# A change to a kernel

A Trainium2 kernel in raw Bass. Each change is traced through the code before it is run; then its result is given, and at the end why.

## The inputs

From the reference program:

~~~python
D_MODEL = 1024
BATCH = 1
SEQ = 512
DEPTH = 2
HEAD_DIM = 64
MEM_LEN = 256
NORM_EPS = 1e-6
Q_BLOCK = 128
NEG_INF = -1e30
FORCE_SCORE = 1e9
NSA_HEADS = 8
NSA_KV_HEADS = 2
NSA_GROUP = NSA_HEADS // NSA_KV_HEADS
NSA_CMP_LEN = 32
NSA_CMP_STRIDE = 16
NSA_SEL_LEN = 64
NSA_TOP_N = 8
NSA_WINDOW = 512
NSA_Q_BLOCK = 64
SWA_HEADS = 8
SWA_KV_HEADS = 2
SWA_GROUP = SWA_HEADS // SWA_KV_HEADS
SWA_WINDOW = 128
MLA_HEADS = 8
MLA_Q_RANK = 256
MLA_KV_RANK = 128
MLA_NOPE_DIM = 64
MLA_ROPE_DIM = 32
MLA_V_DIM = 64
ROPE_THETA = 10000.0
FOX_HEADS = 8
XA_HEADS = 4
N_BRANCH = 4
BRANCH_WIDTH = 512
D_FF = ((8 * D_MODEL + 3 * 256 - 1) // (3 * 256)) * 256
NSA_Q_COLS = NSA_HEADS * HEAD_DIM
NSA_KV_COLS = NSA_KV_HEADS * HEAD_DIM
SWA_Q_COLS = SWA_HEADS * HEAD_DIM
SWA_KV_COLS = SWA_KV_HEADS * HEAD_DIM
FOX_COLS = FOX_HEADS * HEAD_DIM
IN_COLS = sum(IN_SPLITS)
kernel_name = "hybrid_nsa_swa_mla_fox_gated_trunk"
~~~

The reference program's inputs, by name, type and shape:

~~~text
x: float32 [1, 512, 1024]
mem: float32 [1, 256, 1024]
positions: int32 [1, 512]
mix_norm_pre: float32 [2, 1024]
w_in: float32 [2, 1024, 4032]
nsa_cmp_w: float32 [2, 2, 32, 64, 64]
nsa_cmp_pe: float32 [2, 2, 32, 64]
swa_sinks: float32 [2, 8]
mla_q_norm: float32 [2, 256]
mla_w_q_up: float32 [2, 256, 768]
mla_kv_norm: float32 [2, 128]
mla_w_kv_up: float32 [2, 128, 1024]
fox_f_bias: float32 [2, 8]
w_branch: float32 [2, 4, 512, 1024]
w_gate: float32 [2, 4, 1024, 1024]
w_out: float32 [2, 1024, 1024]
mix_norm_post: float32 [2, 1024]
xa_norm_pre: float32 [2, 1024]
xa_mem_norm: float32 [2, 1024]
xa_w_q: float32 [2, 1024, 256]
xa_w_kv: float32 [2, 1024, 512]
xa_w_o: float32 [2, 256, 1024]
xa_norm_post: float32 [2, 1024]
ffn_norm_pre: float32 [2, 1024]
ffn_w_in: float32 [2, 1024, 5632]
ffn_w_out: float32 [2, 2816, 1024]
ffn_norm_post: float32 [2, 1024]
~~~

## The kernel

This version passes the check below. Parts that the changes do not touch are left out, as marked.

~~~python
import math
from contextlib import ExitStack
import concourse.bass as bass
import numpy as np
from concourse import mybir
from concourse.alu_op_type import AluOpType as ALU
F32 = mybir.dt.float32
F32R = mybir.dt.float32r
I32 = mybir.dt.int32
ACT = mybir.ActivationFunctionType
P = 128
S = 512
NT = S // P
D = 1024
KT = D // P
L = 2
M = 256
MT = M // P
EPS = 1e-6
HD = 64
H = 8
KVH = 2
XH = 4
CMP_LEN, CMP_STRIDE = 32, 16
NC = (S - CMP_LEN) // CMP_STRIDE + 1
NCP = NC + 1
WINDOW = 128
ROT = 32
QR, KVR = 256, 128
BW = 512
NB = 4
FF = ((8 * D + 3 * 256 - 1) // (3 * 256)) * 256
FK = FF // P
BIG = 1e30
NO_SINK = 3e38
CREDIT = 2
RING = 4
# ... lines 38 to 40 left out
R_F, R_G, R_R = 0, 32, 64
R_END = R_R + ROT
TURNED = slice(R_R, P)
def offsets(parts):
    at, out = 0, {}
    for name, n in parts:
        out[name] = at
        at += n
    return out, at
UNITS = [("misc", 1), ("nsa", 10), ("gate0", 8), ("swa", 6), ("br0", 4), ("gate1", 8), ("mla", 3), ("br1", 4),
         ("qup", 2), ("kvup", 2), ("gate2", 8), ("br2", 4), ("fox", 12), ("gate3", 8), ("br3", 4), ("wout", 8),
         ("xq", 2), ("xkv", 4), ("xo", 2), ("ffin", 2 * FK), ("ffout", 3 * KT)]
UB, NU = offsets(UNITS)
CHUNKS = [("misc", 1), ("nsa", 10), ("cmp", 2), ("gate0", 8), ("swa", 6), ("br0", 8), ("gate1", 8), ("mla", 3),
          ("br1", 8), ("qup", 8), ("kvup", 8), ("gate2", 8), ("br2", 8), ("fox", 12), ("gate3", 8), ("br3", 8),
          ("wout", 8), ("xq", 2), ("xkv", 4), ("xo", 8), ("ffin", 2 * FK), ("ffout", KT)]
CB, NCH = offsets(CHUNKS)
PASSES = [("cmp", 8), ("sel", 8), ("win", 8), ("swa", 8), ("mla", 8), ("fox", 8), ("xa", XH)]
HB, NHD = offsets(PASSES)
TURNS = [("v_cmp", 1), ("cmp", 32), ("v_sel", 1), ("sel", 32), ("v_win", 1), ("win", 32),
         ("v_swa", 1), ("swa", 32), ("v_mla", 4), ("mla", 32), ("v_fox", 4), ("fox", 32), ("v_xa", 2), ("xa", 16)]
TB, NTN = offsets(TURNS)
ITEMS = [("cmp", 4), ("sel", 4), ("win", 4), ("swa", 4), ("mla", 8), ("fox", 4), ("xa", 2)]
IB, NIT = offsets(ITEMS)
OUTS = [("nsa", 4), ("swa", 8), ("mla", 8), ("fox", 8), ("xa", XH)]
OB, NOUT = offsets(OUTS)
GROUPED = [("cmp", 1), ("sel", 1), ("win", 1), ("swa", 1)]
KGB, NKG = offsets(GROUPED)
NORMS = [("mix_pre", KT), ("mlaq", 2), ("mlakv", 1), ("mix_post", KT), ("xa_pre", KT), ("xa_post", KT),
         ("ffn_pre", KT), ("ffn_post", KT)]
SQB, NSQ = offsets(NORMS)
NB_OF = {name: i for i, (name, _) in enumerate(NORMS)}
NNORM = len(NORMS)
SPLITS = [("mix_pre", KT), ("mlaq", 2), ("mlakv", 1), ("merged", KT), ("xa_pre", KT), ("mem", KT), ("ffn_pre", KT),
          ("ffa", FK)]
SPB, NSP = offsets(SPLITS)
SPLIT_INS = [("mix_pre", KT), ("mlaq", 2), ("mlakv", 1), ("xa_pre", KT), ("mem", KT), ("ffn_pre", KT)]
SIB, NSI = offsets(SPLIT_INS)
assert NU % 2 == 0 and NCH % 2 == 0 and NTN % 2 == 0 and NHD % 2 == 0, (NU, NCH, NTN, NHD)
GAINS = [("mix_pre", KT), ("mix_post", KT), ("xa_pre", KT), ("mem", KT), ("xa_post", KT), ("ffn_pre", KT),
         ("ffn_post", KT), ("mlaq", QR // P), ("mlakv", KVR // P)]
GB, NG = offsets(GAINS)
PARTS = [("cmp", 2), ("br0", 4), ("br1", 4), ("qup", 6), ("kvup", 6), ("br2", 4), ("br3", 4), ("xo", 6)]
PTB, NPT = offsets(PARTS)
NMG = (NB - 1) * KT
RESIDS = [("mix_post", KT), ("xa_post", KT), ("ffn_post", KT)]
RB, NRS = offsets(RESIDS)
PJ_Q = 0
SWA_AT = [4, 5, 10, 15, 6, 7]
PJ_K = {"cmp": 4, "sel": 6, "win": 8, "swa": SWA_AT[4], "fox": 4, "xa": 2}
PJ_V = {"cmp": 5, "sel": 7, "win": 9, "swa": SWA_AT[5], "fox": 8, "xa": 4}
LATENT_AT = [8, 9, 11]
PJ_KV, PJ_N = 8, 16
TWO_PI = 2 * math.pi
MAGIC = 1.5 * 2.0 ** 23
def two_pi_parts():
    parts, rest = [], TWO_PI
    for _ in range(3):
        unit = 2.0 ** (math.floor(math.log2(rest)) - 6)
        parts.append(math.floor(rest / unit) * unit)
        rest -= parts[-1]
    return parts + [rest]
class Pass:
    def __init__(self, name, grouped=False, slopes=False, sink=False, gate=None, filler=(), heads=H):
        self.name, self.grouped, self.slopes, self.sink = name, grouped, slopes, sink
        self.gate, self.filler, self.heads = gate, filler, heads
        self.steps = NT * heads
        self.ahead = 12
        self.rate = -(-(24 * len(filler) - self.ahead) // self.steps) if filler else 0
    def done_at(self, n):
        return -(-(24 * (n + 1) - self.ahead) // self.rate) - 1
    def split_at(self, n):
        done = self.done_at(n - 1)
        return -1 if n == 0 else done + 1 + (2 - done) % 4 * (self.rate <= 6)
    def copied_at(self, n):
        done = self.done_at(n)
        return done + 1 + (3 - done) % 4 * (self.rate <= 6)
    def q_chunk(self, n):
        return SWA_AT[n] if self.name == "swa" else n
    def keys(self, i):
        if self.name == "cmp":
            return 0, NCP
        if self.name == "xa":
            return 0, M
        lo = max(i - 1, 0) if self.name == "swa" else 0
        return lo * P, (i + 1 - lo) * P
    def tiles(self, i):
        k0, w = self.keys(i)
        return (1, w) if w < P else (w // P, P)
    def slope(self, h):
        return 2.0 ** -(h + 1) if self.slopes else 1.0
    def item(self, h):
        if self.name == "mla":
            return h, h % 2, slice(0, P)
        return h // 2, (h // 2) % 2, slice(h % 2 * HD, (h % 2 + 1) * HD)
    def key_slot(self, h):
        return h // (H // KVH) if self.grouped else self.item(h)[1]
    def staged_at(self, n):
        span = self.steps // dict(ITEMS)[self.name]
        return 0 if n == 0 else 1 if n == 1 else span * (n - 1) + 2
def whole(name):
    return [(name, k) for k in range(dict(UNITS)[name])]
CMP = Pass("cmp", grouped=True, slopes=True, gate=0, filler=whole("gate0")[:5])
SEL = Pass("sel", grouped=True, slopes=True, gate=1, filler=whole("gate0")[5:] + whole("swa")[:2])
WIN = Pass("win", grouped=True, slopes=True, gate=2, filler=whole("swa")[2:])
SWA = Pass("swa", grouped=True, slopes=True, sink=True, filler=whole("gate1") + whole("mla"))
MLA = Pass("mla", filler=whole("gate2"))
FOX = Pass("fox", filler=whole("gate3"))
XA = Pass("xa", heads=XH)
def build(nc, x, mem, positions, mix_norm_pre, w_in, nsa_cmp_w, nsa_cmp_pe, swa_sinks, mla_q_norm, mla_w_q_up,
# ... lines 151 to 153 left out
    with ctx:
        def sb(name, shape, dt=F32, stack=ctx):
            return stack.enter_context(nc.sbuf_tensor(name, shape, dt))
        def sem(name):
            return ctx.enter_context(nc.semaphore(name))
# ... lines 159 to 198 left out
        x_spill = nc.dram_tensor("x_spill", (P, KT, S), F32, kind="Internal").ap()
        mem_hat = nc.dram_tensor("mem_hat", (P, KT, M), F32, kind="Internal").ap()
        acc = [ctx.enter_context(nc.psum_tensor(f"acc{k}", [P, S], F32)) for k in range(2)]
        scores = [ctx.enter_context(nc.psum_tensor(f"scores{k}", [P, S], F32)) for k in range(2)]
        turn = [ctx.enter_context(nc.psum_tensor(f"turn{k}", [P, S], F32)) for k in range(2)]
        o_acc = [ctx.enter_context(nc.psum_tensor(f"o_acc{k}", [P, S], F32)) for k in range(2)]
# ... lines 205 to 225 left out
            y_hi = sb("y_hi", [P, BW // P, S], F32R, st)
            y_lo = sb("y_lo", [P, BW // P, S], F32R, st)
            with ExitStack() as mix:
                proj = sb("proj", [P, PJ_N, S], F32, mix)
            with ExitStack() as cross:
                proj_x = sb("proj_x", [P, 6, S], F32, cross)
                m_hi = sb("m_hi", [P, KT, M], F32R, cross)
                m_lo = sb("m_lo", [P, KT, M], F32R, cross)
        with ExitStack() as st:
            a_hi = sb("a_hi", [P, FK, S], F32R, st)
            a_lo = sb("a_lo", [P, FK, S], F32R, st)
        wide_flat = wide[:, :, :].rearrange("p a b -> p (a b)")
        x_tok = wide_flat.rearrange("p (t d) -> p t d", t=NT)
        block_w = [wide_flat.rearrange("p (l e) -> p l e", l=CMP_LEN), block_wv]
        block_in = [proj[:, c:c + 2, :].rearrange("p a b -> p (a b)").rearrange("p (l c) -> p l c", l=CMP_LEN)
                    for c in (14, 12)]
        m_f32 = wide_flat[:, 0:KT * M].rearrange("p (k m) -> p k m", k=KT)
        y_nsa = proj[:, 11:15, :]
        vc_feat = proj[:, 10, 0:NCP]
        logit, cum, exp_neg, softplus = (proj[0:H, 12 + n, :] for n in range(4))
        diag = squares[:, 0, :]
        SUMS, RBC = scores[0], scores[1]
        w_raw = [sem(f"w_raw{k}") for k in range(2)]
        misc_raw = sem("misc_raw")
        turned_raw = sem("turned_raw")
        w_high = sem("w_high")
        w_ready = sem("w_ready")
        w_used = sem("w_used")
        part_ready = sem("part_ready")
        acc_free = [sem(f"acc_free{k}") for k in range(2)]
        q_high = sem("q_high")
        qk_ready = sem("qk_ready")
        kg_high = sem("kg_high")
        kg_low = sem("kg_low")
        scored = sem("scored")
        biased = sem("biased")
        exped = sem("exped")
        turned = sem("turned")
        turn_high = sem("turn_high")
        turn_ready = sem("turn_ready")
        applied = sem("applied")
        sink_added = sem("sink_added")
        inverted = sem("inverted")
        gated = sem("gated")
        divided = sem("divided")
        out_high = sem("out_high")
        nsa_out = sem("nsa_out")
        head_done = sem("head_done")
        squared = sem("squared")
# ... lines 275 to 320 left out
        def off(i):
            return i * (i + 1) // 2 * P
        def bias(ps, i):
            w = ps.keys(i)[1]
            if ps is CMP:
                return dist_cmp[:, i, :]
            if ps is SWA:
                return dist_swa[:, i, 0:w]
            if ps.slopes:
                return dist[:, off(i):off(i) + w]
            if ps is XA:
                return mask[:, 0:w]
            return mask[:, S - w:S]
        def raw_at(l, u, j):
            return l * (8 * NU) + j * 16 + 16 * (u // 2 + 1)
        def unit_at(l, u, j):
            return l * NU + 2 * j + u
        def free_at(l, c, q, j):
            return l * (NCH // 2) + q * j + (c // 2 + 1)
        def wait_apart(eng, signal, value):
            due = eng.to_reg(value)
            eng.wait_ge(s_const, 7)
            eng.wait_ge(signal, due)
        def wait_chunk_read(eng, l, name, c):
            c += CB[name]
            wait_apart(eng, acc_free[c % 2], free_at(l, c, 1, 0) + 1)
        def wait_chunk(eng, l, name, k, j, n):
            q = SHAPE[name.rstrip("0123")][0]
            if n == q - 1:
                eng.wait_ge(w_used, unit_at(l, UB[name] + k, j) + 3)
            else:
                eng.wait_ge(part_ready, l * NPT + (2 * (q - 1)) * j + (PTB[name] + k * (q - 1) + n + 1))
        def units(eng, name, body, first=0, count=None):
            n = (dict(UNITS)[name] if count is None else count)
            if n // 2 > 1:
                with eng.Fori(0, n // 2) as j:
                    body(first, j)
                    body(first + 1, j)
            elif n // 2 == 1:
                body(first, 0)
                body(first + 1, 0)
            if n % 2:
                body(first + n - 1, 0)
        SHAPE = {"misc": (1, KT, P), "nsa": (1, KT, P), "swa": (1, KT, P), "mla": (1, KT, P), "fox": (1, KT, P),
                 "gate": (1, KT, P), "br": (2, BW // P, P), "qup": (4, QR // P, P), "kvup": (4, KVR // P, P),
                 "wout": (1, KT, P), "xq": (1, KT, P), "xkv": (1, KT, P), "xo": (4, XH * HD // P, P),
                 "ffin": (1, KT, P)}
        FF_UNITS = [8, 8, FK - 16]
        block = ctx.enter_context(nc.Block())
        @block.sync
        def _(sp):
            sp.dma_start(x_tok, x[0].rearrange("(t p) d -> p t d", p=P)).then_inc(s_in, 16)
            sp.dma_start(mem_in[:, :, :], mem[0].rearrange("(t p) d -> p t d", p=P)).then_inc(s_in, 16)
            w_in_v = w_in.rearrange("l (k p) n -> l p k n", p=P)
            gate_v = w_gate.rearrange("l b (k p) n -> l b p k n", p=P)
# ... lines 376 to 383 left out
            ff_out_v = ffn_w_out.rearrange("l (k p) n -> l p k n", p=P)
            def slot(u, kts, cols):
                return w_f32[:, u % 2, 0:kts * cols].rearrange("p (k n) -> p k n", k=kts)
            def load(l, name, k, j, src, kts, cols):
                u = UB[name] + k
                sp.wait_ge(w_ready, unit_at(l, u, j) + 1)
                sp.dma_start(slot(u, kts, cols), src).then_inc(w_raw[u % 2], 16)
            sp.wait_ge(s_slot, 1)
            with sp.Fori(0, L) as l:
                u = UB["misc"]
                sp.wait_ge(w_ready, unit_at(l, u, 0) + 1)
                s3 = slot(u, KT, P)
                sp.dma_start(s3[:, :, R_R:R_END], w_in_v[l, :, :, C_MKR:C_FQ]).then_inc(w_raw[u % 2], 16)
                with nc.allow_non_contiguous_dma(reason="narrow projections"):
                    sp.dma_start(s3[:, :, R_F:R_F + H], w_in_v[l, :, :, C_FF:IN_COLS]).then_inc(misc_raw, 16)
                    sp.dma_start(s3[:, :, R_G:R_G + 3 * H], w_in_v[l, :, :, C_NG:C_SQ]).then_inc(misc_raw, 16)
                    for to, c in ((R_END, C_MKR + ROT // 2), (R_END + ROT // 2, C_MKR)):
                        sp.dma_start(s3[:, :, to:to + ROT // 2], w_in_v[l, :, :, c:c + ROT // 2]).then_inc(misc_raw, 16)
                def w_cols(view, name, c0):
                    def body(k, j):
                        load(l, name, k, j, view[:, :, bass.ds(c0 + k * P + j * (2 * P), P)], KT, P)
                    units(sp, name, body)
                def gate(b):
                    w_cols(gate_v[l, b], f"gate{b}", 0)
                def branch(b):
                    def body(k, j):
                        load(l, f"br{b}", k, j, branch_v[l, b, :, :, bass.ds(k * 256 + j * 512, 256)], BW // P, 256)
                    units(sp, f"br{b}", body)
                w_cols(w_in_v[l], "nsa", C_NQ)
                gate(0)
                w_cols(w_in_v[l], "swa", C_SQ)
                branch(0)
                gate(1)
                w_cols(w_in_v[l], "mla", C_MQ)
                branch(1)
                for k in range(2):
                    u = UB["qup"] + k
                    sp.wait_ge(w_ready, unit_at(l, u, 0) + 1)
                    heads = slot(u, QR // P, 4 * P).rearrange("p k (h c) -> p k h c", h=4)
                    cols = q_up_v[l, :, :, k * 4 * (HD + ROT):(k + 1) * 4 * (HD + ROT)].rearrange(
                        "p k (h c) -> p k h c", h=4)
                    with nc.allow_non_contiguous_dma(reason="rotary halves, exchanged"):
                        for kt in range(QR // P):
                            for to, c in ((HD + ROT, HD + ROT // 2), (HD + 3 * ROT // 2, HD)):
                                sp.dma_start(heads[:, kt, :, to:to + ROT // 2],
                                             cols[:, kt, :, c:c + ROT // 2]).then_inc(turned_raw, 16)
                        sp.dma_start(heads[:, 0, :, 0:HD + ROT], cols[:, 0, :, :]).then_inc(turned_raw, 16)
                        sp.dma_start(heads[:, 1, :, 0:HD + ROT], cols[:, 1, :, :]).then_inc(w_raw[u % 2], 16)
                units(sp, "kvup", lambda k, j: load(l, "kvup", k, j, kv_up_v[l, :, :, k * 512:(k + 1) * 512], 1, 512))
                gate(2)
                branch(2)
                w_cols(w_in_v[l], "fox", C_FQ)
                gate(3)
                branch(3)
                w_cols(out_v[l], "wout", 0)
                w_cols(xq_v[l], "xq", 0)
                w_cols(xkv_v[l], "xkv", 0)
                units(sp, "xo", lambda k, j: load(l, "xo", k, j, xo_v[l, :, :, k * 512:(k + 1) * 512], 2, 512))
                units(sp, "ffin", lambda k, j: load(l, "ffin", k, j, ff_in_v[l, :, :, bass.ds(k * FF + j * P, P)],
                                                    KT, P))
                with sp.Fori(0, KT // 2) as c:
                    for half in range(2):
                        k0 = 0
                        for n, kts in enumerate(FF_UNITS):
                            load(l, "ffout", 3 * half + n, 3 * c,
                                 ff_out_v[l, :, k0:k0 + kts, bass.ds(c * (2 * P) + half * P, P)], kts, P)
                            k0 += kts
            for t in range(NT):
                sp.wait_ge(s_act, KT + 2 * (t + 1))
                sp.dma_start(out[0].rearrange("(t p) d -> p t d", p=P)[:, t, :], x_tok[:, t, :]).then_inc(s_out, 16)
            sp.wait_ge(s_out, 16 * NT)
        @block.gpsimd
        def _(pool):
# ... lines 457 to 477 left out
            pool.memset(inv_row[:, 0:R_R], 0.0)
            for n in range(ROT // 2):
                f = float(np.float32(10000.0 ** (-n / (ROT // 2))))
                pool.memset(inv_row[:, R_R + n:R_R + n + 1], -f)
                pool.memset(inv_row[:, R_R + ROT // 2 + n:R_R + ROT // 2 + n + 1], f)
            pool.memset(ones[:, :], 1.0)
            pool.memset(half_neg[:, :], -0.5)
# ... lines 485 to 559 left out
        def _(act):
            def split_high_part(l, u, j):
                act.wait_ge(w_raw[u % 2], raw_at(l, u, j))
                act.wait_ge(w_used, unit_at(l, u, j) + 1)
                nc.scalar.activation(w_hi[:, u % 2, :], w_f32[:, u % 2, :], ACT.Copy).then_inc(w_high, 1)
            def next_unit(l, name, k, j):
                split_high_part(l, UB[name] + k + 1, j)
            def evac(l, name, k, j, n, out_ap, in_ap=None, func=ACT.Copy, scale=1.0):
                q = SHAPE[name.rstrip("0123")][0]
                c = CB[name] + k * q + n
                wait_chunk(act, l, name, k, j, n)
                src = acc[c % 2][0:out_ap.shape[0], 0:out_ap.shape[-1]]
                nc.scalar.activation(out_ap, src, func, scale=scale).then_inc(acc_free[c % 2], 1)
            def project(l, name, to, scale=1.0, table=None):
                q = SHAPE[name][0]
                def body(k, j):
                    next_unit(l, name, k, j)
                    for n in range(q):
                        by = scale if table is None else evac_scale[:, table, bass.ds(2 * j + k, 1)]
                        evac(l, name, k, j, n, to(k * q + n, 2 * q * j), scale=by)
                units(act, name, body)
            def square_chunk(l, name, c, src, scale=1.0):
                sq = l * NSQ + SQB[name] + c
                act.wait_ge(summed, sq + (2 if c == 0 else 1))
                if c == 0:
                    act.wait_ge(rbc_ready, l * NNORM + (NB_OF[name] + 1))
                nc.scalar.activation(squares[:, c % 2, :], src, ACT.Square, scale=scale).then_inc(squared, 1)
            def split_chunk(l, name, c, dst, src):
                act.wait_ge(split_in, l * NSI + (SIB[name] + c + 1))
                nc.scalar.activation(dst, src, ACT.Copy).then_inc(split_high, 1)
            def norm_split(l, name, before):
                act.wait_ge(w_used, unit_at(l, UB[before], 0) + 2)
                for c in range(KT):
                    split_chunk(l, name, c, h_hi[:, c, :], work[:, c % 2, :])
            def turn_high_part(l, name, n, k, dst, src):
                t = l * NTN + n + (TB[name] + k)
                act.wait_ge(turned, t + 3)
                nc.scalar.activation(dst, src, ACT.Copy).then_inc(turn_high, 1)
            def value_turns(l, name, count, rows, tiles):
                for n in range(count):
                    bank = turn[(TB[name] + n) % 2]
                    turn_high_part(l, name, 0, n, v_hi[0:rows, 0:tiles, n * P:(n + 1) * P],
                                   bank[0:rows, 0:tiles * P].rearrange("p (t f) -> p t f", t=tiles))
            def attend(l, ps, key_chunk=None):
# ... lines 604 to 608 left out
                def copy_filler(n):
                    name, k = ps.filler[n]
                    if name == "mla":
                        evac(l, name, k, 0, 0, proj[:, LATENT_AT[k], :])
                    elif name == "swa":
                        evac(l, name, k, 0, 0, proj[:, SWA_AT[k], :], scale=evac_scale[:, 0, k:k + 1])
                    else:
                        evac(l, name, k, 0, 0, wide[:, k, :], func=ACT.Tanh, scale=0.5)
                def split_group_keys():
                    if ps is CMP:
                        wait_chunk_read(act, l, "cmp", 0)
                    act.wait_ge(scored, st + 4 * NT)
                    for kv in range(KVH):
                        for half in range(2):
                            src = kg32[:, kv, :] if ps is CMP else proj[kv * HD:(kv + 1) * HD, key_chunk, :]
                            ins = nc.scalar.activation(k_hi[half * HD:(half + 1) * HD, kv, 0:keys], src, ACT.Copy)
                    ins.then_inc(kg_high, 1)
                def stage(n):
                    act.wait_ge(scored, st + (4 * NT + span * (n - 1)))
                    if ps is MLA:
                        nc.scalar.activation(k_hi[0:HD, n % 2, :], proj[0:HD, PJ_KV + n, :], ACT.Copy)
                        nc.scalar.activation(q_hi[:, n % 2, :], proj[:, n, :], ACT.Copy).then_inc(q_high, 1)
                    else:
                        if not ps.grouped:
                            nc.scalar.activation(k_hi[:, n % 2, 0:keys], buf[:, PJ_K[ps.name] + n, 0:keys], ACT.Copy)
                        nc.scalar.activation(q_hi[:, n % 2, :], buf[:, ps.q_chunk(n), :], ACT.Copy).then_inc(q_high, 1)
                def probabilities(s):
                    h, i = divmod(s, NT)
                    w = ps.keys(i)[1]
                    act.wait_ge(biased, st + (s + 3))
                    if ps.sink:
                        nc.scalar.activation(sink_exp[:, s % 4:s % 4 + 1], neg_max[:, s % 4:s % 4 + 1], ACT.Exp,
                                             bias=head_now[:, h, 1:2])
                    nc.scalar.activation(ring[:, s % RING, 0:w], ring[:, s % RING, 0:w], ACT.Exp,
                                         bias=neg_max[:, s % 4:s % 4 + 1], scale=-1.0,
                                         accum_out=row_sum[:, s % 4:s % 4 + 1]).then_inc(exped, 1)
                def high(s):
                    n, rows = ps.tiles(s % NT)
                    act.wait_ge(applied, st + (s + 1))
                    turn_high_part(l, ps.name, 0, s, p_hi[0:rows, s % 2, 0:n * P],
                                   turn[(TB[ps.name] + s) % 2][0:rows, 0:n * P])
                def out_high_part(h):
                    if ps is WIN:
                        if h % 2:
                            act.wait_ge(head_done, l * NHD + (HB[ps.name] + h + 3))
                            nc.scalar.activation(y_hi[:, h // 2, :], y_nsa[:, h // 2, :], ACT.Copy).then_inc(out_high, 1)
                    elif ps.gate is None:
                        act.wait_ge(applied, st + (4 * h + 6))
                        nc.scalar.activation(y_hi[h % 2 * HD:(h % 2 + 1) * HD, h // 2, :], o_acc[h % 2][0:HD, :],
                                             ACT.Copy).then_inc(out_high, 1)
                if ps.filler:
                    next_unit(l, *ps.filler[0], 0)
                if ps.grouped:
                    split_group_keys()
                for s in range(ps.steps + 4):
                    for n in range(items):
                        if ps.staged_at(n) == s:
                            stage(n)
                    if s < ps.steps:
                        probabilities(s)
                    if 1 <= s <= ps.steps:
                        high(s - 1)
                    for n, (name, k) in enumerate(ps.filler):
                        if ps.copied_at(n) == s:
                            copy_filler(n)
                        if ps.split_at(n) == s:
                            next_unit(l, name, k, 0)
                    if s >= 6 and (s - 6) % 4 == 0:
                        out_high_part((s - 6) // 4)
            def branch(l, b):
                units(act, f"br{b}", lambda k, j: next_unit(l, f"br{b}", k, j))
            def out_chunk(l, name, k, j, n, scale, nm, c):
                ch = CB[name] + c
                wait_chunk(act, l, name, k, j, n)
                square_chunk(l, nm, c, acc[ch % 2][:, :], scale)
                nc.scalar.activation(wide[:, c, :], acc[ch % 2][:, :], ACT.Copy, scale=scale).then_inc(acc_free[ch % 2], 1)
            for c in range(KT):
                act.wait_ge(s_pe, c + 2)
                nc.scalar.activation(trunk[:, c, :], turn[(c + 1) % 2][:, :], ACT.Copy).then_inc(s_act, 1)
            act.wait_ge(s_reduced, 1)
            r = slice(R_R, R_END)
            nc.scalar.activation(cos_sin[R_END:P, :], ang[r, 0, :], ACT.Sin)
            nc.scalar.activation(cos_sin[r, :], ang[r, 1, :], ACT.Sin).then_inc(s_table, 1)
            with act.Fori(0, L) as l:
                act.wait_ge(misc_raw, l * 64 + 64)
                split_high_part(l, 0, 0)
                for c in range(KT):
                    act.wait_ge(trunk_new, l * NRS + 1)
                    act.wait_ge(s_act, KT)
                    square_chunk(l, "mix_pre", c, trunk[:, c, :])
                norm_split(l, "mix_pre", "misc")
                next_unit(l, "misc", 0, 0)
                evac(l, "misc", 0, 0, 0, narrow[:, :])
                project(l, "nsa", lambda c, r_: proj[:, bass.ds(r_ + c, 1), :], table=0)
                act.wait_ge(ng_turned, l + 1)
                act.wait_ge(s_act, KT)
                nc.scalar.activation(gate_tanh[:, :, :], SUMS[:, 0:NT * 3 * H].rearrange("p (t g) -> p t g", t=NT),
                                     ACT.Tanh, scale=0.5).then_inc(ng_tanh, 1)
                value_turns(l, "v_cmp", 1, NCP, 1)
                attend(l, CMP)
                value_turns(l, "v_sel", 1, P, NT)
                attend(l, SEL, PJ_K["sel"])
                value_turns(l, "v_win", 1, P, NT)
                attend(l, WIN, PJ_K["win"])
                branch(l, 0)
                value_turns(l, "v_swa", 1, P, NT)
                attend(l, SWA, PJ_K["swa"])
                branch(l, 1)
                wait_chunk_read(act, l, "mla", 1)
                wait_chunk_read(act, l, "mla", 2)
                for c in range(2):
                    square_chunk(l, "mlaq", c, proj[:, LATENT_AT[c], :])
                for c in range(2):
                    split_chunk(l, "mlaq", c, y_hi[:, c, :], work[:, c % 2, :])
                square_chunk(l, "mlakv", 0, proj[:, LATENT_AT[2], :])
                split_chunk(l, "mlakv", 0, y_hi[:, 2, :], work[:, 0, :])
                for k in range(2):
                    if k == 0:
                        act.wait_ge(turned_raw, l * 160 + 160)
                    next_unit(l, "qup", k, 0)
                    for n in range(4):
                        c = 4 * k + n
                        act.wait_ge(rope, l * 12 + (6 + c))
                        nc.scalar.activation(proj[0:HD, c, :], acc[(CB["qup"] + c) % 2][0:HD, :], ACT.Copy,
                                             scale=-(HD + ROT) ** -0.5).then_inc(acc_free[(CB["qup"] + c) % 2], 1)
                project(l, "kvup", lambda c, r_: proj[:, PJ_KV + c, :])
                act.wait_ge(rope, l * 12 + 5)
                for e in range(2):
                    nc.scalar.activation(k_hi[HD:P, e, :], narrow[TURNED, :], ACT.Copy).then_inc(rot_high, 1)
                value_turns(l, "v_mla", 4, P, NT)
                attend(l, MLA)
                branch(l, 2)
                project(l, "fox", lambda c, r_: proj[:, bass.ds(r_ + c, 1), :], table=1)
                act.wait_ge(forget, l * 9 + 2)
                nc.scalar.activation(exp_neg, logit, ACT.Exp, scale=-1.0).then_inc(forget_act, 1)
                act.wait_ge(forget_act, l * 2 + 1)
                nc.scalar.activation(softplus, exp_neg, ACT.Ln, bias=1.0).then_inc(forget_act, 1)
                value_turns(l, "v_fox", 4, P, NT)
                attend(l, FOX)
                branch(l, 3)
                act.wait_ge(w_used, unit_at(l, UB["wout"], 0) + 2)
                for c in range(KT):
                    act.wait_ge(merged, l * NMG + (NMG - KT + c + 1))
                    nc.scalar.activation(h_hi[:, c, :], trunk[:, c, :], ACT.Copy).then_inc(split_high, 1)
                for c in range(KT):
                    next_unit(l, "wout", c, 0)
                    out_chunk(l, "wout", c, 0, 0, 0.5, "mix_post", c)
                for c in range(KT):
                    act.wait_ge(trunk_new, l * NRS + (RB["mix_post"] + c + 2))
                    square_chunk(l, "xa_pre", c, trunk[:, c, :])
                norm_split(l, "xa_pre", "xq")
                next_unit(l, "xq", 0, 0)
                for c in range(KT):
                    split_chunk(l, "mem", c, m_hi[:, c, :], work[:, c % 2, 0:M])
                evac(l, "xq", 0, 0, 0, proj_x[:, 0, :], scale=-(HD ** -0.5))
                next_unit(l, "xq", 1, 0)
                evac(l, "xq", 1, 0, 0, proj_x[:, 1, :], scale=-(HD ** -0.5))
                project(l, "xkv", lambda c, r_: proj_x[:, bass.ds(r_ + (2 + c), 1), 0:M])
                value_turns(l, "v_xa", 2, P, MT)
                attend(l, XA)
                for c in range(KT):
                    if c % 4 == 0:
                        next_unit(l, "xo", c // 4, 0)
                    out_chunk(l, "xo", c // 4, 0, c % 4, 1.0, "xa_post", c)
                for c in range(KT):
# ... lines 774 to 776 left out
                def ff(j, last=False):
                    next_unit(l, "ffin", 0, j)
                    c = CB["ffin"]
                    wait_chunk(act, l, "ffin", 0, j, 0)
                    act.wait_ge(split_ready, l * NSP + j + SPB["ffa"])
                    nc.scalar.activation(work[:, 0, :], acc[c % 2][:, :], ACT.Tanh, scale=0.5).then_inc(ff_tanh, 1)
                    next_unit(l, "ffin", 1, j)
                    act.wait_ge(acc_free[(c + 1) % 2], free_at(l, c + 1, 1, j) + 1)
                    nc.scalar.activation(a_hi[:, bass.ds(j, 1), :], work[:, 0, :], ACT.Copy).then_inc(split_high, 1)
                with act.Fori(0, FK) as j:
                    ff(j)
                for c in range(KT):
                    for n in range(3):
                        if c < KT - 1 or n < 2:
                            next_unit(l, "ffout", 3 * c + n, 0)
                    ch = CB["ffout"] + c
                    act.wait_ge(w_used, unit_at(l, UB["ffout"] + 3 * c + 2, 0) + 3)
# ... lines 794 to 800 left out
        def _(pe):
# ... lines 802 to 806 left out
            def product(dst, lhs, rhs, n, count, last_sem=None, added=0):
                (lh, ll), (rh, rl) = lhs, rhs
                a, b = ((lh, rh), (lh, rl), (ll, rh))[n % 3]
                ins = nc.tensor.matmul(dst, a, b, start=(n == 0 and not added), stop=(n == count - 1))
                if last_sem is not None and n == count - 1:
                    ins.then_inc(last_sem, 1)
                return ins
            def weights(u, kts, cols, kt, c0, width):
                a = kt * cols + c0
                return w_hi[:, u % 2, a:a + width], w_lo[:, u % 2, a:a + width]
            def unit_terms(l, name, k, j, n0, n1, rhs, free=S):
# ... lines 818 to 820 left out
                for n in range(n0, n1):
# ... lines 822 to 825 left out
                    if r == 0:
                        pe.wait_ge(acc_free[c % 2], free_at(l, c, q, j))
                    cols = P if name == "misc" else q * width
                    product(acc[c % 2][0:width, 0:free], weights(u, kts, cols, r // 3, m * width, width), rhs(r // 3),
                            r, per, w_used if m == q - 1 else part_ready)
            def whole_unit(l, name, k, j, rhs, free=S):
                q, kts, _ = SHAPE[name.rstrip("0123")]
                unit_terms(l, name, k, j, 0, 3 * q * kts, rhs, free)
            def h_rhs(kt):
                return h_hi[:, kt, :], h_lo[:, kt, :]
            def y_rhs(kt):
                return y_hi[:, kt, :], y_lo[:, kt, :]
            def spread_rstd(l, name):
                n = dict(NORMS)[name]
                pe.wait_ge(summed, l * NSQ + (SQB[name] + n + 2))
                for i in range(NT):
                    ins = nc.tensor.matmul(SUMS[:, i:i + 1], square_sum[:, i * P:(i + 1) * P], ones[:, 0:1],
                                           start=True, stop=True)
                ins.then_inc(token_sums, 1)
                pe.wait_ge(diag_ready, l * NNORM + NB_OF[name] + 1)
                nc.tensor.matmul(RBC[:, :], ones[:, :], diag, start=True, stop=True).then_inc(rbc_ready, 1)
            def turn_bank(l, name, n, k):
                t = TB[name] + k
                if name in ("v_cmp", "v_mla"):
                    wait_apart(pe, turn_ready, l * NTN + n + (t + 1))
                else:
                    pe.wait_ge(turn_ready, l * NTN + n + (t + 1))
                return turn[t % 2]
            def value_turns(l, name, count, src, rows=P, tiles=NT):
                for n in range(count):
                    bank = turn_bank(l, name, 0, n)
                    for t in range(tiles):
                        ins = nc.tensor.transpose(bank[0:rows, t * P:(t + 1) * P], src(n, t), ident[:, :])
                    ins.then_inc(turned, 1)
            def attend(l, ps):
                st = l * (4 * NHD) + 4 * HB[ps.name]
                def filler_terms(n0, n1):
                    for n, (name, k) in enumerate(ps.filler):
                        a, b = max(n0 - 24 * n, 0), min(n1 - 24 * n, 24)
                        if a < b:
                            unit_terms(l, name, k, 0, a, b, h_rhs)
# ... lines 867 to 882 left out
                def turn_probs(s):
                    n, w = ps.tiles(s % NT)
                    bank = turn_bank(l, ps.name, 0, s)
                    pe.wait_ge(divided, st + (s + 1))
                    for t in range(n):
                        ins = nc.tensor.transpose(bank[0:w, t * P:(t + 1) * P], ring[:, s % RING, t * w:(t + 1) * w],
                                                  ident[:, :])
                    ins.then_inc(turned, 1)
# ... lines 891 to 913 left out
            def branch(l, b):
                if b == 0:
                    wait_apart(pe, nsa_out, l * 4 + 4)
                else:
                    wait_apart(pe, head_done, l * NHD + (HB[("swa", "mla", "fox")[b - 1]] + H + 2))
                units(pe, f"br{b}", lambda k, j: whole_unit(l, f"br{b}", k, j, y_rhs))
            def when_split(l, name, rhs):
                waited = set()
                def of_chunk(kt):
                    if kt not in waited:
                        pe.wait_ge(split_ready, l * NSP + (SPB[name] + kt + 1))
                    waited.add(kt)
                    return rhs(kt)
                return of_chunk
            def project(l, name, rhs=h_rhs, free=S, after=None):
                count = dict(UNITS)[name]
                if after is None:
                    units(pe, name, lambda k, j: whole_unit(l, name, k, j, rhs, free))
                    return
                whole_unit(l, name, 0, 0, when_split(l, after, rhs), free)
                if count > 1:
                    whole_unit(l, name, 1, 0, rhs, free)
                if count > 2:
                    with pe.Fori(0, count // 2 - 1) as j:
                        whole_unit(l, name, 2, j, rhs, free)
                        whole_unit(l, name, 3, j, rhs, free)
            def wait_split(l, name, n):
                wait_apart(pe, split_ready, l * NSP + SPB[name] + n)
# ... lines 942 to 968 left out
            with pe.Fori(0, L) as l:
# ... lines 970 to 993 left out
                attend(l, CMP)
                value_turns(l, "v_sel", 1, lambda n, t: proj[:, PJ_V["sel"], t * P:(t + 1) * P])
                attend(l, SEL)
                value_turns(l, "v_win", 1, lambda n, t: proj[:, PJ_V["win"], t * P:(t + 1) * P])
                attend(l, WIN)
                branch(l, 0)
                value_turns(l, "v_swa", 1, lambda n, t: proj[:, PJ_V["swa"], t * P:(t + 1) * P])
                attend(l, SWA)
                branch(l, 1)
# ... lines 1003 to 1006 left out
                wait_split(l, "mlakv", 1)
                project(l, "kvup", lambda kt: (y_hi[:, 2, :], y_lo[:, 2, :]))
                wait_chunk_read(pe, l, "kvup", 7)
                for n in range(4):
# ... lines 1011 to 1020 left out
                wait_chunk_read(pe, l, "fox", 11)
                value_turns(l, "v_fox", 4, lambda n, t: proj[:, PJ_V["fox"] + n, t * P:(t + 1) * P])
                attend(l, FOX)
                branch(l, 3)
# ... lines 1025 to 1032 left out
                wait_split(l, "mem", KT)
                project(l, "xkv", lambda kt: (m_hi[:, kt, :], m_lo[:, kt, :]), free=M)
                wait_chunk_read(pe, l, "xkv", 3)
                value_turns(l, "v_xa", 2, lambda n, t: proj_x[:, PJ_V["xa"] + n, t * P:(t + 1) * P], tiles=MT)
                attend(l, XA)
                pe.wait_ge(head_done, l * NHD + NHD + 2)
# ... lines 1039 to 1043 left out
                for c in range(KT):
# ... lines 1045 to 1047 left out
                    for k, kts in enumerate(FF_UNITS):
                        u = UB["ffout"] + 3 * c + k
                        pe.wait_ge(w_ready, unit_at(l, u, 0) + 3)
                        for kt in range(kts):
                            if c == 0:
                                pe.wait_ge(split_ready, l * NSP + (SPB["ffa"] + kt0 + kt + 1))
                            for m in range(3):
                                ins = product(acc[ch % 2][:, :], weights(u, kts, P, kt, 0, P),
                                              (a_hi[:, kt0 + kt, :], a_lo[:, kt0 + kt, :]), n, 3 * FK)
                                n += 1
                        ins.then_inc(w_used, 1)
# ... lines 1059 to 1070 left out
        def _(dve):
# ... lines 1072 to 1079 left out
            def split_rest(l, u, j):
                dve.wait_ge(w_high, unit_at(l, u, j) + 1)
                nc.vector.tensor_tensor(w_lo[:, u % 2, :], w_f32[:, u % 2, :], w_hi[:, u % 2, :].bitcast(F32),
                                        ALU.subtract).then_inc(w_ready, 1)
            def next_unit(l, name, k, j):
                split_rest(l, UB[name] + k + 1, j)
            def gain(l, name, c):
                return gains[:, bass.ds(l * NG + (GB[name] + c), 1)]
            def rstd_rows(l, name, width):
                n = dict(NORMS)[name]
                dve.wait_ge(token_sums, l * NNORM + NB_OF[name] + 1)
                nc.vector.tensor_scalar(mean_sq[:, :], SUMS[:, 0:NT], 1.0 / width, EPS, ALU.mult,
                                        ALU.add).then_inc(ms_ready, 1)
                dve.wait_ge(rstd_ready, l * NNORM + NB_OF[name] + 1)
                nc.vector.tensor_tensor(diag.rearrange("p (t c) -> p t c", t=NT),
                                        ident[:, :].unsqueeze(1).to_broadcast([P, NT, P]),
                                        rstd[:, :].unsqueeze(2).to_broadcast([P, NT, P]), ALU.mult).then_inc(diag_ready, 1)
                dve.wait_ge(rbc_ready, l * NNORM + (NB_OF[name] + 2))
            def rest_of_chunk(l, name, c, dst, src, high):
                dve.wait_ge(split_high, l * NSP + (SPB[name] + c + 1))
                nc.vector.tensor_tensor(dst, src, high.bitcast(F32), ALU.subtract).then_inc(split_ready, 1)
            def norm(l, name, width, src, hi, lo):
                n = dict(NORMS)[name]
                rstd_rows(l, name, width)
                for c in range(n + 1):
                    if c < n:
                        if c > 1:
                            dve.wait_ge(split_ready, l * NSP + (SPB[name] + c - 1))
                        nc.vector.scalar_tensor_tensor(work[:, c % 2, :], src(c), gain(l, name, c), RBC[:, :], ALU.mult,
                                                       ALU.mult).then_inc(split_in, 1)
                    if c > 0:
                        rest_of_chunk(l, name, c - 1, lo(c - 1), work[:, (c - 1) % 2, :], hi(c - 1))
            def h_norm(l, name):
                norm(l, name, D, lambda c: trunk[:, c, :], lambda c: h_hi[:, c, :], lambda c: h_lo[:, c, :])
            def add_to_trunk(l, name, phase):
                rstd_rows(l, name, D)
# ... lines 1116 to 1127 left out
            def turn_rest(l, name, n, k, dst, bank, high):
                t = l * NTN + n + (TB[name] + k)
                dve.wait_ge(turn_high, t + 1)
                nc.vector.tensor_tensor(dst, bank, high.bitcast(F32), ALU.subtract).then_inc(turn_ready, 1)
            def value_turns(l, name, count, rows, tiles):
                for n in range(count):
                    bank = turn[(TB[name] + n) % 2][0:rows, 0:tiles * P].rearrange("p (t f) -> p t f", t=tiles)
                    at = (slice(0, rows), slice(0, tiles), slice(n * P, (n + 1) * P))
                    turn_rest(l, name, 0, n, v_lo[at], bank, v_hi[at])
            def attend(l, ps, key_chunk=None):
# ... lines 1138 to 1141 left out
                def split_group_keys():
                    dve.wait_ge(kg_high, l * NKG + (KGB[ps.name] + 1))
                    own = [slice(0, HD) if ps is CMP else slice(kv * HD, (kv + 1) * HD) for kv in range(KVH)]
                    for kv in range(KVH):
                        src = kg32[:, kv, :] if ps is CMP else proj[own[kv], key_chunk, :]
                        ins = nc.vector.tensor_tensor(k_lo[own[kv], kv, 0:keys], src,
                                                      k_hi[own[kv], kv, 0:keys].bitcast(F32), ALU.subtract)
                    ins.then_inc(kg_low, 1)
                    dve.wait_ge(kg_low, l * NKG + (KGB[ps.name] + 1))
                    for kv in range(KVH):
                        other = slice(HD, P) if own[kv].start == 0 else slice(0, HD)
                        nc.vector.tensor_copy(k_lo[other, kv, 0:keys], k_lo[own[kv], kv, 0:keys].bitcast(F32))
                def stage(n):
                    dve.wait_ge(q_high, l * NIT + (IB[ps.name] + n + 1))
                    if ps is MLA:
                        nc.vector.tensor_tensor(k_lo[0:HD, n % 2, :], proj[0:HD, PJ_KV + n, :],
                                                k_hi[0:HD, n % 2, :].bitcast(F32), ALU.subtract)
                    elif not ps.grouped:
                        nc.vector.tensor_tensor(k_lo[:, n % 2, 0:keys], buf[:, PJ_K[ps.name] + n, 0:keys],
                                                k_hi[:, n % 2, 0:keys].bitcast(F32), ALU.subtract)
                    nc.vector.tensor_tensor(q_lo[:, n % 2, :], buf[:, ps.q_chunk(n), :], q_hi[:, n % 2, :].bitcast(F32),
                                            ALU.subtract).then_inc(qk_ready, 1)
                def bias_scores(s):
                    h, i = divmod(s, NT)
                    w = ps.keys(i)[1]
                    dve.wait_ge(turned, l * NTN + (TB[ps.name] + max(s - RING + CREDIT, 0) + 1))
                    due = dve.to_reg(st + (4 * NT + s + 1))
                    dve.wait_ge(s_masked, 3 * NT)
                    dve.wait_ge(scored, due)
                    nc.vector.tensor_tensor_reduce(
                        ring[:, s % RING, 0:w], scores[s % 2][:, 0:w], bias(ps, i), ps.slope(h),
                        head_now[:, h, 0:1] if ps.sink else NO_SINK, ALU.add, ALU.min,
                        neg_max[:, s % 4:s % 4 + 1]).then_inc(biased, 1)
# ... lines 1175 to 1210 left out
                def nsa_rest(c):
                    dve.wait_ge(out_high, l * NOUT + (OB["nsa"] + c + 1))
                    nc.vector.tensor_tensor(y_lo[:, c, :], y_nsa[:, c, :], y_hi[:, c, :].bitcast(F32),
                                            ALU.subtract).then_inc(nsa_out, 1)
# ... lines 1215 to 1219 left out
                for s in range(ps.steps + 4):
# ... lines 1221 to 1232 left out
                    for n, (name, k) in enumerate(ps.filler):
                        if ps.split_at(n) + 1 == s:
                            next_unit(l, name, k, 0)
                    if s >= 6 and (s - 6) % 4 == 0:
                        out((s - 6) // 4)
                    if ps is WIN and s >= 11 and (s - 11) % 8 == 0:
                        nsa_rest((s - 11) // 8)
            def branch(l, b):
                def body(k, j):
                    next_unit(l, f"br{b}", k, j)
                    for n in range(2):
                        c = CB[f"br{b}"] + 2 * k + n
                        i = 4 * j + 2 * k + n
                        wait_chunk(dve, l, f"br{b}", k, j, n)
                        if b == 0:
                            dve.wait_ge(x_saved, l * 16 + 16)
                            dst = trunk[:, bass.ds(i, 1), :]
                        else:
                            dst = work[:, n, :]
                        nc.vector.scalar_tensor_tensor(dst, wide[:, bass.ds(i, 1), :], 1.0, acc[c % 2][:, :], ALU.add,
                                                       ALU.mult).then_inc(acc_free[c % 2], 1)
                        if b > 0:
                            dve.wait_ge(acc_free[c % 2], free_at(l, c, 2, j) + 1)
                            m = trunk[:, bass.ds(i, 1), :]
                            nc.vector.tensor_tensor(m, m, dst, ALU.add).then_inc(merged, 1)
                units(dve, f"br{b}", body)
            def project(l, name):
                units(dve, name, lambda k, j: next_unit(l, name, k, j))
# ... lines 1261 to 1273 left out
            def rotated_queries(l):
                for k in range(2):
                    next_unit(l, "qup", k, 0)
                    for n in range(4):
                        c = 4 * k + n
                        wait_chunk(dve, l, "qup", k, 0, n)
                        nc.vector.scalar_tensor_tensor(proj[TURNED, c, :], acc[(CB["qup"] + c) % 2][TURNED, :],
                                                       -(HD + ROT) ** -0.5, cos_sin[TURNED, :], ALU.mult,
                                                       ALU.mult).then_inc(rope, 1)
# ... lines 1283 to 1467 left out
_INS = ["x", "mem", "positions", "mix_norm_pre", "w_in", "nsa_cmp_w", "nsa_cmp_pe", "swa_sinks", "mla_q_norm",
# ... lines 1469 to 1471 left out
def kernel(**inputs):
# ... lines 1473 to 1476 left out
    for name in _INS:
        a = np.ascontiguousarray(inputs[name])
        arrays[f"in_{name}_dram"] = a
        args.append(nc.dram_tensor(f"in_{name}_dram", a.shape, mybir.dt.from_np(a.dtype), kind="ExternalInput").ap())
    args.append(nc.dram_tensor("out_dram", (1, S, D), F32, kind="ExternalOutput").ap())
# ... lines 1482 to 1485 left out
~~~

## The check

Each version is built for the chip and then run in the instruction-level simulator with its race detector on. The run must end, and the outputs must be finite and agree with the reference within bounds. A version can fail by a data race, a semaphore race, a deadlock, NaN or inf, wrong values, a read of memory that it has not written, or a refusal by the build. The simulator fills memory that was never written with NaN and refuses most reads of bytes that still belong to an earlier tile.

## Change 1, to the kernel above

~~~diff
--- before.py
+++ after.py
@@ -247,7 +247,7 @@
         SUMS, RBC = scores[0], scores[1]
         w_raw = [sem(f"w_raw{k}") for k in range(2)]
         misc_raw = sem("misc_raw")
-        turned_raw = sem("turned_raw")
+        turned_raw = [sem(f"turned_raw{k}") for k in range(2)]
         w_high = sem("w_high")
         w_ready = sem("w_ready")
         w_used = sem("w_used")
@@ -426,8 +426,8 @@
                         for kt in range(QR // P):
                             for to, c in ((HD + ROT, HD + ROT // 2), (HD + 3 * ROT // 2, HD)):
                                 sp.dma_start(heads[:, kt, :, to:to + ROT // 2],
-                                             cols[:, kt, :, c:c + ROT // 2]).then_inc(turned_raw, 16)
-                        sp.dma_start(heads[:, 0, :, 0:HD + ROT], cols[:, 0, :, :]).then_inc(turned_raw, 16)
+                                             cols[:, kt, :, c:c + ROT // 2]).then_inc(turned_raw[k], 16)
+                        sp.dma_start(heads[:, 0, :, 0:HD + ROT], cols[:, 0, :, :]).then_inc(turned_raw[k], 16)
                         sp.dma_start(heads[:, 1, :, 0:HD + ROT], cols[:, 1, :, :]).then_inc(w_raw[u % 2], 16)
                 units(sp, "kvup", lambda k, j: load(l, "kvup", k, j, kv_up_v[l, :, :, k * 512:(k + 1) * 512], 1, 512))
                 gate(2)
@@ -676,7 +676,13 @@
                     if s >= 6 and (s - 6) % 4 == 0:
                         out_high_part((s - 6) // 4)
             def branch(l, b):
-                units(act, f"br{b}", lambda k, j: next_unit(l, f"br{b}", k, j))
+                if b == 1:
+                    for k in range(4):
+                        if k == 3:
+                            act.wait_ge(turned_raw[0], l * 80 + 80)
+                        next_unit(l, "br1", k, 0)
+                else:
+                    units(act, f"br{b}", lambda k, j: next_unit(l, f"br{b}", k, j))
             def out_chunk(l, name, k, j, n, scale, nm, c):
                 ch = CB[name] + c
                 wait_chunk(act, l, name, k, j, n)
@@ -724,7 +730,7 @@
                 split_chunk(l, "mlakv", 0, y_hi[:, 2, :], work[:, 0, :])
                 for k in range(2):
                     if k == 0:
-                        act.wait_ge(turned_raw, l * 160 + 160)
+                        act.wait_ge(turned_raw[1], l * 80 + 80)
                     next_unit(l, "qup", k, 0)
                     for n in range(4):
                         c = 4 * k + n
~~~

### Trace

**Step 1. The hunks, in order.**
- Hunk 1: `turned_raw` becomes a list of two semaphores, `turned_raw0` and `turned_raw1`.
- Hunk 2 (SP, `qup` loads): the four narrow copies per unit and the `heads[:, 0, :, 0:HD + ROT]` copy now increment `turned_raw[k]`. The last copy still increments `w_raw[u % 2]`.
- Hunk 3 (ACT, `branch`): for `b == 1` the `Fori` from `units` becomes a Python loop over k = 0..3 with j = 0, and k = 3 gains `act.wait_ge(turned_raw[0], l * 80 + 80)`.
- Hunk 4 (ACT, `qup`): the wait on `turned_raw` at `l * 160 + 160` becomes a wait on `turned_raw[1]` at `l * 80 + 80`.

**Step 2. Names and semaphore count.** Does the list leave a use of the bare name behind? The printed uses are the two increments in SP and the one wait in ACT, and all three are rewritten. The names `turned_raw0` and `turned_raw1` repeat no printed semaphore name. The kernel takes one semaphore more than before. The Trainium skill's overview gives 256 per NeuronCore. The printed declarations number a few dozen, though lines 275 to 320 are left out and may hold more. No printed line suggests a shortage.

**Step 3. Who increments, and how much.** Per layer and per k, the loop `for kt in range(QR // P)` has 2 trips, and `for to, c in (...)` has 2 entries, so there are 4 copies. The `heads[:, 0, ...]` copy makes 5, and 5 × 16 = 80. The old total over both k was 160, matching the old constant. Now `turned_raw[0]` reaches 80 after layer 0 and 160 after layer 1, and `turned_raw[1]` does the same. The waits want 80 at l = 0 and 160 at l = 1, so each wait needs every increment so far. Five DMAs share one semaphore, and the Trainium skill's DMA page warns that a partial count over DMAs in flight proves nothing; here the full count is asked for, so no subset can satisfy it. In the SP loop `k` is the unit index, and the inner names are `kt`, `to` and `c`, so the subscript is not shadowed.

**Step 4. The unrolled branch: are the indices the same?** The offsets in `UB` run misc 0, nsa 1, gate0 11, swa 19, br0 25, gate1 29, mla 37, br1 40, qup 44, kvup 46. The old ACT loop ran `Fori(0, 2)` with bodies k = 0 and 1, and `next_unit` splits `UB + k + 1` with j:
- k = 0, j = 0: u = 41; k = 1, j = 0: u = 42.
- k = 0, j = 1: u = 41, with `unit_at` = l·NU + 2 + 41 = l·NU + 43 and slot 41 % 2 = 1.
- k = 1, j = 1: u = 42, `unit_at` = l·NU + 44, slot 0.

The new loop gives u = 41, 42, 43, 44 with j = 0. For u = 43, `raw_at` is 16·(21 + 1) = 352; the old value was 16 + 16·(20 + 1) = 352. For u = 44 it is 16·23 = 368; the old value was 16 + 16·22 = 368. `unit_at` and the slots agree (43 % 2 = 1, 44 % 2 = 0). Four `w_high` increments remain, so DVE's `w_high` waits see the same counts. The four trips are identical to the old ones apart from the new wait.

**Step 5. Which unit does the k = 3 wait guard?** At k = 3 `next_unit` splits unit 44, the first `qup` unit, whose narrow copies increment `turned_raw[0]`. The wait stands before `split_high_part`, which reads `w_f32[:, 0, :]`. The old code read that slot here after `w_raw[0]` alone, and met the wait for 160 only later. The new code has the count of 80 in addition to `w_raw[0]`, so all six copies into the slot are complete before the ACT read. DVE's `split_rest` of unit 44 follows through `w_high`, which the ACT instruction increments. The read is ordered by its own semaphores and does not lean on queue order.

**Step 6. Does the new wait close a cycle?** SP issues unit 44's copies after `sp.wait_ge(w_ready, unit_at(l, 44, 0) + 1)`, that is l·NU + 45. PE's printed wait for a ready unit is `unit_at + 3`, so `w_ready` starts two ahead, and 45 means units 0 to 42 have been split by DVE. ACT splits 42 at k = 1 and 43 at k = 2, both before the new wait. DVE's `branch` body splits 41, then 42, and between them waits for the chunks of unit 40, which need nothing from ACT beyond earlier units. So `w_ready` reaches 45 while ACT stands at k = 3.

The old code already waited here for `w_raw[0]` at 368, raised by the sixth copy of the same unit. SP issues the five others before that one, so the new wait adds no engine to the chain. At l = 1 the same holds with counts shifted by NU and by 80.

**Step 7. The moved wait in the `qup` loop.** At k = 0, `next_unit(l, "qup", 0, 0)` splits unit 45, in slot 1. Its five side copies increment `turned_raw[1]`, and the wait for 80 precedes the split. Has the smaller wait lost anything? The old 160 also covered unit 44, and step 5 now has that part earlier on the same ACT stream. For progress, SP's gate for unit 45 is `w_ready` ≥ l·NU + 46, so unit 43 must be split by DVE. ACT gave its high part at k = 2, and DVE reaches it in its `branch` body for j = 1. Nothing in that path waits on ACT's `qup` part. At k = 1, unit 46 is `kvup`, which has no side copies and needs no wait here.

**Step 8. Could the next layer's increments meet this layer's waits?** Layer 1's copies into `turned_raw[0]` are gated by `w_ready` ≥ NU + 45. Those counts come from DVE splits that follow ACT's `w_high` increments after layer 0's wait in ACT's program. The increment to 160 is therefore ordered after the wait for 80. The same chain holds for `turned_raw[1]`.

**Step 9. Operands, and the other branches.** The new instruction is a semaphore wait with an expression in `l`, of the same form as the wait it replaces. No tensor operand, engine or memory changes. At k = 3 it stands before the `w_raw` and `w_used` waits, as the old one stood in the `qup` loop. Branches 0, 2 and 3 take the `else` arm with the old text. PE and DVE keep their `units` loops for br1, and ACT has no cross-engine loop barrier to match in the printed code.

**Step 10. Forecast.** No count, order or index was found to disagree. The riskiest new access is ACT's read of slot 0 for unit 44 behind the new wait, and it is closed by `act.wait_ge(turned_raw[0], l * 80 + 80)` against five copies of 16 each, gated by a `w_ready` value that ACT has already enabled. The left-out lines could hold another use of `turned_raw`, but none printed does. The version is expected to pass.

Verdict before the run: it passes the check (chance of passing: 95 in 100).

### Result

The version passed the check. It also gave the right result on a Trainium2 chip.

## Why change 1 passed

A near version failed with a semaphore race:

~~~text
SemaphoreRace: SP (I-354) increments semaphore 103:turned_raw from 80 to 96 and is not ordered after Activation (I-3008)'s wait for it >= 80, which can be met by SP (I-323) (incremented it to 16), SP (I-328) (incremented it to 32), SP (I-333) (incremented it to 48), SP (I-338) (incremented it to 64), SP (I-341) (incremented it to 80) and also by SP (I-328) (incremented it to 32), SP (I-333) (incremented it to 48), SP (I-338) (incremented it to 64), SP (I-341) (incremented it to 80) and this update: on hardware the wait may pass after either.
~~~

From that version to this one:

~~~diff
--- before.py
+++ after.py
@@ -248,5 +248,5 @@
         w_raw = [sem(f"w_raw{k}") for k in range(2)]
         misc_raw = sem("misc_raw")
-        turned_raw = sem("turned_raw")
+        turned_raw = [sem(f"turned_raw{k}") for k in range(2)]
         w_high = sem("w_high")
         w_ready = sem("w_ready")
@@ -427,6 +427,6 @@
                             for to, c in ((HD + ROT, HD + ROT // 2), (HD + 3 * ROT // 2, HD)):
                                 sp.dma_start(heads[:, kt, :, to:to + ROT // 2],
-                                             cols[:, kt, :, c:c + ROT // 2]).then_inc(turned_raw, 16)
-                        sp.dma_start(heads[:, 0, :, 0:HD + ROT], cols[:, 0, :, :]).then_inc(turned_raw, 16)
+                                             cols[:, kt, :, c:c + ROT // 2]).then_inc(turned_raw[k], 16)
+                        sp.dma_start(heads[:, 0, :, 0:HD + ROT], cols[:, 0, :, :]).then_inc(turned_raw[k], 16)
                         sp.dma_start(heads[:, 1, :, 0:HD + ROT], cols[:, 1, :, :]).then_inc(w_raw[u % 2], 16)
                 units(sp, "kvup", lambda k, j: load(l, "kvup", k, j, kv_up_v[l, :, :, k * 512:(k + 1) * 512], 1, 512))
@@ -680,5 +680,5 @@
                     for k in range(4):
                         if k == 3:
-                            act.wait_ge(turned_raw, l * 160 + 80)
+                            act.wait_ge(turned_raw[0], l * 80 + 80)
                         next_unit(l, "br1", k, 0)
                 else:
@@ -731,5 +731,5 @@
                 for k in range(2):
                     if k == 0:
-                        act.wait_ge(turned_raw, l * 160 + 160)
+                        act.wait_ge(turned_raw[1], l * 80 + 80)
                     next_unit(l, "qup", k, 0)
                     for n in range(4):
~~~

The weakest place is the new k = 3 wait before unit 44 is split. SP may issue unit 45's copies once `w_ready` reaches l·NU + 46. Since `w_ready` starts two ahead, that means DVE has split units 0 to 43. ACT gave unit 43's high part at k = 2, so nothing holds unit 45's copies until ACT has passed the k = 3 wait.

In the near version both units raise one `turned_raw`, and ACT waits there for `l * 160 + 80`. The message names this: SP (I-354) takes the semaphore from 80 to 96 unordered with Activation (I-3008)'s wait for >= 80. Four of unit 44's five increments plus I-354 also make 80, so the wait could pass with I-323's copy not landed.

Here `.then_inc(turned_raw[k], 16)` gives each unit its own count. 5 × 16 = 80 per layer, so each wait needs every increment issued so far. Layer 1's increments need unit 42 (or 43) of layer 1 to be split, which follows layer 0's waits in ACT's program.

The rule comes from the message; the Trainium skill's DMA page supports it by asking for one semaphore per in-flight slot.

The trace in hindsight. The forecast was right. Step 3 decided it: 4 + 1 copies of 16 give 80 per layer on each semaphore, so no subset meets a wait. Step 8 closed the next layer's increments. Step 7 found the gate for unit 45 (unit 43 split) but used it only for progress; it did not say that this same gate lets unit 45's copies run beside the k = 3 wait, which is what the split semaphores answer. Step 2's semaphore total and step 10's other uses of `turned_raw` rested on left-out lines; the build and both runs of this version settle them.

To carry over. When a wait on a counter shared by several DMAs is moved earlier or made smaller, check whether DMAs of the next buffer can already be issued before that wait passes and without being ordered after the increments it counts; if they can and the wait does not ask for the total with them, their increments can stand in for a missing one, and giving each buffer its own semaphore, as here, is one cure.
